# A change to a kernel

A Trainium2 kernel in Tile. Each change is traced through the code before it is run; then its result is given, and at the end why.

## The inputs

From the reference program:

~~~python
D_MODEL = 1024
BATCH = 1
SEQ = 512
DEPTH = 2
N_MIXERS = 2
RMS_EPS = 1e-6
GM_CHUNK = 128
GM_WIDTH = 2 * D_MODEL
GM_GROUPS = 8
GM_GROUP_DIM = GM_WIDTH // GM_GROUPS
RET_QK_DIM = 256
RET_HEADS = D_MODEL // RET_QK_DIM
RET_V_DIM = 2 * D_MODEL // RET_HEADS
RET_CHUNK = 128
ROPE_BASE = 10000.0
D_FF = 4 * D_MODEL
N_A = (DEPTH + 1) // 2
N_B = DEPTH // 2
kernel_name = "hybrid_gmlp_retention_trunk"
_drawn_inputs = setup_inputs
def setup_inputs(seed: int = 0) -> dict:
    key = jax.random.key(seed)
    ks = jax.random.split(key, 16)
    f32 = jnp.float32
    nrm = lambda k, shape, scale: jax.random.normal(k, shape, f32) * scale
    return {
        "x": nrm(ks[0], (BATCH, SEQ, D_MODEL), 1.0),
        "norm_mix_g": 1.0 + nrm(ks[1], (DEPTH, D_MODEL), 0.02),
        "norm_ffn_g": 1.0 + nrm(ks[2], (DEPTH, D_MODEL), 0.02),
        "a_w_in": nrm(ks[3], (N_A, D_MODEL, 2 * GM_WIDTH), D_MODEL ** -0.5),
        "a_b_in": nrm(ks[4], (N_A, 2 * GM_WIDTH), 0.02),
        "a_v_norm_g": 1.0 + nrm(ks[5], (N_A, GM_WIDTH), 0.02),
        "a_w_s": nrm(ks[6], (N_A, GM_GROUPS, GM_CHUNK, GM_CHUNK), GM_CHUNK ** -0.5),
        "a_b_s": 1.0 + nrm(ks[7], (N_A, GM_GROUPS, GM_CHUNK), 0.02),
        "a_w_out": nrm(ks[8], (N_A, GM_WIDTH, D_MODEL), GM_WIDTH ** -0.5),
        "b_w_in": nrm(ks[9], (N_B, D_MODEL, 2 * RET_HEADS * (RET_QK_DIM + RET_V_DIM)), D_MODEL ** -0.5),
        "b_head_norm_g": 1.0 + nrm(ks[10], (N_B, RET_HEADS * RET_V_DIM), 0.02),
        "b_w_out": nrm(ks[11], (N_B, RET_HEADS * RET_V_DIM, D_MODEL), (RET_HEADS * RET_V_DIM) ** -0.5),
        "mlp_w1": nrm(ks[12], (DEPTH, D_MODEL, D_FF), D_MODEL ** -0.5),
        "mlp_w2": nrm(ks[13], (DEPTH, D_FF, D_MODEL), D_FF ** -0.5),
        "final_norm_g": 1.0 + nrm(ks[14], (D_MODEL,), 0.02),
    }
def setup_inputs(seed=0):
    import zlib
    import numpy as np
    out = dict(_drawn_inputs(seed))
    spreads = {}
    factors = {'a_b_in': 2.947,
     'a_v_norm_g': 16.573,
     'a_b_s': 18.127,
     'b_head_norm_g': 147.601,
     'final_norm_g': 23.462,
     'norm_ffn_g': 4.578}
    for name, (base, spread) in spreads.items():
        noise = np.random.default_rng([zlib.crc32(name.encode()), seed]).standard_normal(out[name].shape)
        drawn = base * np.exp(spread * noise) if base else spread * noise
        out[name] = __import__('jax').numpy.asarray(drawn.astype(out[name].dtype))
    for name, factor in factors.items():
        out[name] = (out[name] * factor).astype(out[name].dtype)
    return out
~~~

## The kernel

This version passes the check below. Parts that the changes do not touch are left out, as marked.

~~~python
from contextlib import ExitStack
import numpy as np
import concourse.bass as bass
import concourse.tile as tile
from concourse import mybir
from concourse.masks import make_identity
from concourse._compat import with_exitstack
F32 = mybir.dt.float32
F32R = mybir.dt.float32r
I32 = mybir.dt.int32
AF = mybir.ActivationFunctionType
ALU = mybir.AluOpType
PSUM = bass.MemoryType.PSUM
P = 128
T = 512
D = 1024
KD = D // P
NT = T // P
FF = 4096
GW = 2048
H = 4
DK = 256
DV = 512
EPS = 1e-6
GELU_C = 0.7978845608028654
GELU_K = 0.044715
# ... lines 27 to 37 stand in the diff
        raw = Raw(w[rows[0] : rows[1], c : c + 256].rearrange("(k p) n -> p k n", p=P))
        for i in range(2):
            out.append(Piece(raw, (slice(None), slice(None), slice(i * P, (i + 1) * P)), [P, 8, P]))
    return out
def pieces_t(w, rows, cols, parts=1):
    out = []
    for r in range(rows[0], rows[1], 512):
        raw = Raw(w[r : r + 512, cols[0] : cols[1]].rearrange("(k p) n -> p k n", p=P), parts)
        for i in range(2):
            out.append(Piece(raw, (slice(None), slice(2 * i, 2 * i + 2), slice(None)), [P, 2, 512]))
    return out
def pieces_o(w, rows, cols):
    out = []
    for c in range(cols[0], cols[1], 512):
        raw = Raw(w[rows[0] : rows[1], c : c + 512].rearrange("(k p) n -> p k n", p=P))
        for i in range(2):
            out.append(Piece(raw, (slice(None), slice(None), slice(i * 256, (i + 1) * 256)), [P, 4, 256]))
    return out
@with_exitstack
def trunk(ctx, tc, x, norm_mix_g, norm_ffn_g, a_w_in, a_b_in, a_v_norm_g, a_w_s, a_b_s, a_w_out,
          b_w_in, b_head_norm_g, b_w_out, mlp_w1, mlp_w2, final_norm_g, trig, decay, out):
    nc = tc.nc
# ... lines 60 to 70 stand in the diff
        return work.tile([P, T], F32, tag=tag, name=name, bufs=bufs)
    def zt(name):
        return tmp(name, "z", 4)
    def z2t(name):
        return tmp(name, "z2", 4)
    def acc(name):
        return psum.tile([P, 512], F32, tag="acc", name=name, bufs=6)
    def mis(name):
        return psum.tile([P, 512], F32, tag="mis", name=name, bufs=2)
    def f32(ap):
        return ap.bitcast(F32)
    ident = keep.tile([P, P], F32, name="ident")
    onesr = keep.tile([P, P], F32R, name="onesr")
    rows = keep.tile([P, P], F32, name="rows")
    rows2 = keep.tile([16, P], F32, name="rows2")
    gT = keep.tile([P, 80], F32, name="gT")
    wide = keep.tile([P, D], F32, name="wide")
    rbc, r2bc = wide[:, 0:T], wide[:, T:D]
    r4 = keep.tile([P, NT], F32, name="r4")
    rh4 = keep.tile([P, NT], F32, name="rh4")
    vgh = keep.tile([P, 16], F32, name="vgh")
    ssqv = keep.tile([P, NT, 4], F32, name="ssqv")
    rs4 = keep.tile([P, NT], F32, name="rs4")
    r2 = keep.tile([P, NT], F32, name="r2")
    ssf = keep.tile([P, NT, 2], F32, name="ssf")
    ms0 = keep.tile([P, NT], F32, name="ms0")
# ... lines 97 to 104 stand in the diff
        norm_mix_g.rearrange("l (k p) -> (l k) p", p=P),
        norm_ffn_g.rearrange("l (k p) -> (l k) p", p=P),
        a_v_norm_g.rearrange("l (k p) -> (l k) p", p=P),
        b_head_norm_g.rearrange("l (k p) -> (l k) p", p=P),
        a_b_in[0:1, 0:GW].rearrange("l (k p) -> (l k) p", p=P),
    ]
    nc.scalar.dma_start(out=rows2, in_=vecs[0])
    nc.scalar.copy(out=onesr, in_=rows)
    MIX, FFN, VG, HG, BU = 0, 16, 32, 48, 64
# ... lines 114 to 132 stand in the diff
                nc.gpsimd.dma_start(out=r.tile, in_=src, accum_op=ALU.add)
            pos["raw"] += 1
    def prep_tiles(i):
        p = order[i]
        p.hi = wts.tile(p.shape, F32R, tag="wH", name=f"wH{i}", bufs=4)
        p.lo = wts.tile(p.shape, F32R, tag="wL", name=f"wL{i}", bufs=3)
    def prep(upto, low=None):
# ... lines 140 to 155 stand in the diff
    def advance():
        for g in list(pending):
            if next(g, "end") == "end":
                pending.remove(g)
    def flush():
        while pending:
            advance()
    def refill():
        n = pos["done"]
        prep(n + (LOOK if n >= 4 else 1), n + (LOOK - 1 if n >= 4 else 1))
# ... lines 166 to 173 stand in the diff
    def mm3(ps, ah, al, bh, bl, start, stop, resumed=False):
        for i, (a, b) in enumerate(((ah, bh), (ah, bl), (al, bh))):
            nc.tensor.matmul(ps, lhsT=a, rhs=b, start=start and i == 0, stop=stop and i == 2, skip_group_check=resumed)
    state = {}
# ... lines 178 to 184 stand in the diff
    def squares(k, gcol):
        if k == 0:
            state["ssq"] = tmp(f"ssq{gcol}", "ssq", 1)
            nc.scalar.activation(state["ssq"], xT[k], AF.Square)
        else:
            sq = tmp(f"sq{gcol}_{k}", "sq")
            nc.scalar.activation(sq, xT[k], AF.Square)
            nc.gpsimd.tensor_tensor(out=state["ssq"], in0=state["ssq"], in1=sq, op=ALU.add)
    def rsqrt(dst, a, n, name):
        y, t = [work.tile([P, n], F32, tag=f"rs{i}_{n}", name=f"{name}_{i}", bufs=2) for i in range(2)]
        nc.vector.tensor_scalar(out=t.bitcast(I32), in0=a.bitcast(I32), scalar1=1, scalar2=None, op0=ALU.logical_shift_right)
        nc.vector.tensor_scalar(out=y.bitcast(I32), in0=t.bitcast(I32), scalar1=-1.0, scalar2=float(0x5F3759DF - (1 << 31)), op0=ALU.mult, op1=ALU.add)
        for i in range(3):
            nc.vector.tensor_mul(t, y, y)
            nc.vector.scalar_tensor_tensor(out=t, in0=t, scalar=0.5, in1=a, op0=ALU.mult, op1=ALU.mult)
            nc.vector.scalar_tensor_tensor(out=dst if i == 2 else y, in0=t, scalar=1.5, in1=y, op0=ALU.subtract, op1=ALU.mult)
# ... lines 201 to 205 left out
    def split(src, name, low=nc.vector):
        tag = "uz" if src.shape[1] == T else "small"
        hi, lo = [work.tile(list(src.shape), F32R, tag=tag, name=f"{name}_{i}", bufs=2) for i in range(2)]
        nc.scalar.copy(out=hi, in_=src)
        low.tensor_tensor(out=lo, in0=src, in1=f32(hi), op=ALU.subtract)
        return hi, lo
    def stats(ssq, dst, scale, name):
        hi, lo = split(ssq, f"st_{name}", nc.gpsimd)
        yield
        ps = mis(f"st_{name}")
        nc.tensor.matmul(ps, lhsT=onesr, rhs=hi, start=True, stop=False)
        nc.tensor.matmul(ps, lhsT=onesr, rhs=lo, start=False, stop=True)
        own = tmp(f"own_{name}", "uz")
        a = work.tile([P, NT], F32, tag="ms", name=f"ms_{name}", bufs=2)
        nc.vector.tensor_tensor(out=by_token(own), in0=by_token(ps), in1=diag_mask, op=ALU.mult)
# ... lines 221 to 226 left out
        for part in split(src, f"sp_{name}"):
# ... lines 228 to 231 left out
        ps = mis(f"bc_{name}")
        nc.tensor.matmul(ps, lhsT=onesr, rhs=d[0], start=True, stop=False)
        nc.tensor.matmul(ps, lhsT=onesr, rhs=d[1], start=False, stop=True)
        nc.scalar.copy(out=dst, in_=ps)
# ... lines 236 to 244 left out
    def mm_o(p, t, ps, bH, bL):
        ts = slice(t * P, (t + 1) * P)
        for k in range(4):
            mm3(ps, p.hi[:, k, ts], p.lo[:, k, ts], bH[:, k, :], bL[:, k, :], k == 0, k == 3)
    def feat(p, bufs, evac, name, behind=None, bank=acc):
        def run(p):
            ps = bank(name)
            mm_f(p, ps, *bufs(), range(8), 7)
            advance()
            refill()
            if behind:
                behind()
            launch(evac(ps))
        step(run, p)
    def feat_late(p, q, evacs, name):
        def run(p, q):
            pa, pb = acc(f"{name}a"), acc(f"{name}b")
            flush()
            for r, ps in ((p, pa), (q, pb)):
                mm_f(r, ps, hH, hL, range(7), 7)
            for r, ps in ((p, pa), (q, pb)):
                mm_f(r, ps, hH, hL, [7], 7)
            advance()
            refill()
            launch(evacs[0](pa))
            launch(evacs[1](pb))
        step(run, p, q)
    def tokens(plist, bufs, evac, name, behind=None, last=None):
        accs = {}
        behind = behind or {}
        def one(i):
            def run(p):
                if i == 0:
                    for n in range(NT):
                        accs[n] = acc(f"{name}_{n}")
                aH, aL = bufs()
                for n in range(NT):
                    s = slice(n * P, (n + 1) * P)
                    for k in range(2):
                        kk = 2 * i + k
                        mm3(accs[n], aH[kk][:, s], aL[kk][:, s], p.hi[:, k, :], p.lo[:, k, :], kk == 0, kk == 7)
                advance()
                refill()
                if i in behind:
                    behind[i]()
                if i == 3:
                    for n in range(NT):
                        launch(evac(n, accs[n]))
            return run
        for i, p in enumerate(plist[:2] if last else plist):
            step(one(i), p)
        if last:
            step(lambda *ps: last(bufs, accs, evac, *ps), *plist[2:])
    def hs():
        return hH, hL
    win = a_w_in[0]
    v_raw, gu, yH, yL, bx = {}, {}, {}, {}, {}
    xr2 = [big([P, 2, NT, 256], F32, f"xr{b}") for b in range(2)]
    xb = x.rearrange("o (n p) d -> p (o n) d", p=P)
    def load_x(b, h=None):
        s = slice(0, 256) if h is None else slice(h * P, (h + 1) * P)
        nc.sync.dma_start(out=xr2[b // 2][:, b % 2, :, s], in_=xb[:, :, b * 256 + s.start : b * 256 + s.stop])
    def load_a():
        bx["v"] = big([P, GW], F32, "bvb")
        nc.sync.dma_start(out=bx["v"], in_=a_b_in[0, GW : 2 * GW].partition_broadcast(P))
        bx["ws"] = big([P, 2, 8, P], F32, "ws")
        nc.sync.dma_start(out=bx["ws"][:, 0], in_=a_w_s[0].rearrange("g t s -> t g s"))
    def columns(src, lo, hi):
        n = hi - lo
        ps = mis(f"g_t{lo}")
        nc.tensor.transpose(ps[:, 0:n], src[0:n, :], ident[0:n, 0:n])
        nc.vector.tensor_copy(gT[:, lo:hi], ps[:, 0:n])
    def x_chunk(k, first=None):
        ps = (mis, acc)[k // 2 % 2](f"xt{k}")
# ... lines 319 to 324 stand in the diff
            first[1]()
            nc.vector.scalar_tensor_tensor(out=hL[k], in0=ps, scalar=g, in1=f32(hH[k]), op0=ALU.mult, op1=ALU.subtract)
            nc.scalar.copy(out=xT[k], in_=ps)
        else:
            nc.scalar.copy(out=xT[k], in_=ps)
            norm_split(k, MIX)
    def ws_prep():
        w = bx["ws"]
        for i in range(2):
            ps = mis(f"wst{i}")
            for g in range(4):
                nc.tensor.transpose(ps[:, g * P : (g + 1) * P], w[:, 0, 4 * i + g, :], ident)
            nc.scalar.copy(out=w[:, 1, 4 * i : 4 * i + 4, :], in_=ps.rearrange("p (g t) -> p g t", t=P))
# ... lines 338 to 340 left out
        nc.gpsimd.tensor_scalar(out=bsh, in0=bsh, scalar1=0.5, scalar2=None, op0=ALU.mult)
        nc.gpsimd.tensor_scalar(out=vgh, in0=gT[:, VG : VG + 16], scalar1=0.5, scalar2=None, op0=ALU.mult)
    def gelu2(dst, z, z2):
        nc.vector.scalar_tensor_tensor(out=z2, in0=z2, scalar=1.0 / GELU_K, in1=z, op0=ALU.add, op1=ALU.mult)
        nc.scalar.activation(z2, z2, AF.Tanh, scale=GELU_C * GELU_K)
        yield
        nc.vector.scalar_tensor_tensor(out=dst, in0=z2, scalar=1.0, in1=z, op0=ALU.add, op1=ALU.mult)
    def evac_v(j):
        def ev(n, ps):
            if n == 0:
                v_raw[j] = big([P, NT, 512], F32, f"v{j}")
            z, z2 = zt(f"vz{j}_{n}"), z2t(f"vs{j}_{n}")
            nc.vector.scalar_tensor_tensor(out=z, in0=ps, scalar=r4[:, n : n + 1], in1=bx["v"][:, j * 512 : (j + 1) * 512], op0=ALU.mult, op1=ALU.add)
            nc.scalar.activation(z2, z, AF.Square)
            yield
            yield from gelu2(v_raw[j][:, n, :], z, z2)
            nc.scalar.activation(z2, v_raw[j][:, n, :], AF.Square, accum_out=ssqv[:, n, j : j + 1])
        return ev
# ... lines 359 to 370 left out
    def evac_u(f):
        def ev(ps):
            j, c = f // 4, f % 4
            if c == 0:
                gu[j] = big([P, 4, T], F32, f"gu{j}")
            z, z2 = zt(f"uz{f}"), z2t(f"us{f}")
            nc.vector.tensor_mul(z, ps, rbc)
            nc.scalar.activation(z, z, AF.Identity, bias=gT[:, BU + f : BU + f + 1])
            nc.scalar.activation(z2, z, AF.Square)
            yield
            yield from gelu2(gu[j][:, c, :], z, z2)
        return ev
    def gate(f):
        j, c, g = f // 4, f % 4, f // 2
        ps = mis(f"sg{f}")
        for n in range(NT):
            nc.tensor.matmul(ps[:, n * P : (n + 1) * P], lhsT=v_raw[j][:, n, c * P : (c + 1) * P], rhs=bx["ws"][:, 1, g, :], start=True, stop=True)
        def gen():
            if c == 0:
                yH[j] = big([P, 4, T], F32R, f"yH{j}")
                yL[j] = big([P, 4, T], F32R, f"yL{j}")
            s = zt(f"sg{f}")
            nc.vector.scalar_tensor_tensor(
# ... lines 394 to 397 left out
                op0=ALU.mult,
                op1=ALU.add,
            )
            nc.gpsimd.tensor_tensor(out=s, in0=s, in1=gu[j][:, c, :], op=ALU.mult)
            yield
            nc.scalar.copy(out=yH[j][:, c, :], in_=s)
            yield
            nc.vector.tensor_sub(out=yL[j][:, c, :], in0=s, in1=f32(yH[j][:, c, :]))
        launch(gen())
    def evac_x(gcol=None, scaled=False):
        def ev(i, ps):
            if scaled:
                t = tmp(f"xs{i}", "uz")
                nc.vector.tensor_mul(t, ps, r2bc)
                nc.vector.tensor_add(xT[i], xT[i], t)
            else:
                nc.vector.tensor_add(xT[i], xT[i], ps)
# ... lines 415 to 428 stand in the diff
                    if behind:
                        behind()
                ev(2 * i + t, ps)
        step(run, p)
    def nxt(g, times=1):
        return lambda: [next(g, None) for _ in range(times)]
    nrm = norm("mix0")
    vl = [pieces_t(win, (0, D), (GW + 512 * j, GW + 512 * (j + 1)), parts=4 if j == 0 else 1) for j in range(4)]
    accs0 = {}
    def two_chunks(i):
        prep(i + 2)
        for k in (2 * i + 2, 2 * i + 3):
            x_chunk(k)
        for k in (2 * i, 2 * i + 1):
            squares(k, MIX)
    def v0(i):
        def run(p):
            if i == 0:
                for n in range(NT):
                    accs0[n] = acc(f"v0_{n}")
            if i in (1, 2):
                two_chunks(i)
            for k in range(2):
# ... lines 452 to 454 left out
                if i == 3:
                    prep(5 + k)
                    if k == 0:
                        squares(6, MIX)
                        squares(7, MIX)
                    next(nrm)
                wh, wl = p.hi[:, k, :], p.lo[:, k, :]
                for j, (h, w) in enumerate(((hH, wh), (hH, wl), (hL, wh))):
# ... lines 463 to 494 left out
    do(lambda: v_scale(2))
# ... lines 496 to 501 left out
    do(advance)
    for i in range(4):
        O(1, i, 8 + i)
        if i == 2:
            do(lambda: v_scale(3))
# ... lines 507 to 510 left out
    do(flush)
    for i in range(4):
        O(3, i)
    aH, aL = {}, {}
    def evac_a(q, i):
        def ev(ps):
            b = 2 * q + i // 4
            if i % 4 == 0:
                aH[b] = big([P, 4, T], F32R, f"aH{q}_{i}")
                aL[b] = big([P, 4, T], F32R, f"aL{q}_{i}")
            h, l = aH[b][:, i % 4, :], aL[b][:, i % 4, :]
            r, s = zt(f"r{i}"), z2t(f"rr{i}")
            nc.scalar.activation(r, ps, AF.Relu)
            nc.scalar.activation(s, r, AF.Square)
            nc.vector.tensor_mul(h, r, r)
            yield
            nc.vector.tensor_sub(out=l, in0=s, in1=f32(h))
        return ev
    def acts(q):
# ... lines 530 to 563 stand in the diff
    tab, qk, vv, pp, oo, gt = {}, {}, {}, {}, {}, {}
    POFF = [0, 512, 896, 1152]
    def load_b():
        tab["t"] = big([P, 4, T], F32, "trg")
        nc.sync.dma_start(out=tab["t"][:, 0:2, :], in_=trig)
        tab["d"] = big([P, H, T], F32, "dec")
        nc.sync.dma_start(out=tab["d"], in_=decay)
    def trig_scaled():
        for i in range(2):
            nc.vector.tensor_mul(tab["t"][:, 2 + i, :], tab["t"][:, i, :], rbc)
    def rope(h, which, pa, pb):
        cos, sin = tab["t"][:, 2, :], tab["t"][:, 3, :]
        if which == 0:
            qk[h] = (big([P, 4, T], F32R, f"qkH{h}"), big([P, 4, T], F32R, f"qkL{h}"))
        m = [zt(f"m{h}{which}{i}") for i in range(4)]
# ... lines 579 to 582 left out
        nc.gpsimd.tensor_tensor(out=m[0], in0=m[0], in1=m[1], op=ALU.subtract)
        nc.gpsimd.tensor_tensor(out=m[2], in0=m[2], in1=m[3], op=ALU.add)
        yield
        for i, mm in ((0, m[0]), (1, m[2])):
            hi, lo = qk[h][0][:, 2 * which + i, :], qk[h][1][:, 2 * which + i, :]
            nc.scalar.copy(out=hi, in_=mm)
            nc.vector.tensor_sub(out=lo, in0=mm, in1=f32(hi))
    def qk_unit(h, behind=None):
        behind = behind or {}
        for which in range(2):
            c0 = (QW, KW)[which] + h * DK
            pl = pieces_f(bw, (0, D), (c0, c0 + DK))
            got = []
            def evac(ps, which=which, got=got):
                got.append(ps)
                return rope(h, which, *got) if len(got) == 2 else iter(())
            for i in range(2):
                feat(pl[i], hs, evac, f"qk{h}{which}{i}", behind.get(2 * which + i))
    def evac_vv(h):
        def ev(n, ps):
            if n == 0:
                vv[h] = (big([P, NT, DV], F32R, f"vvH{h}"), big([P, NT, DV], F32R, f"vvL{h}"))
            hi, lo = vv[h][0][:, n, :], vv[h][1][:, n, :]
            nc.scalar.activation(hi, ps, AF.Copy, scale=r4[:, n : n + 1])
            nc.vector.scalar_tensor_tensor(out=lo, in0=ps, scalar=r4[:, n : n + 1], in1=f32(hi), op0=ALU.mult, op1=ALU.subtract)
            return iter(())
        return ev
    def scores(h, j):
# ... lines 611 to 614 left out
        ps = mis(f"sc{h}{j}")
# ... lines 616 to 618 left out
        def gen():
            pm = tmp(f"pm{h}{j}", "sq")
            hi, lo = pp[h][0][:, POFF[j] : POFF[j] + n], pp[h][1][:, POFF[j] : POFF[j] + n]
# ... lines 622 to 626 left out
    def av(h, c):
# ... lines 628 to 630 left out
        ph, pl = pp[h]
        ps = mis(f"av{h}{c}")
# ... lines 633 to 666 left out
    def evac_g(h, c):
        def ev(ps):
            if c == 0:
                gt[h] = big([P, 4, T], F32, f"gt{h}")
            z, s = zt(f"gz{h}{c}"), z2t(f"gs{h}{c}")
            nc.vector.tensor_mul(z, ps, rbc)
            nc.scalar.activation(s, z, AF.Sigmoid)
            yield
            nc.vector.tensor_mul(gt[h][:, c, :], z, s)
        return ev
    def v_unit(h, behind=None):
        tokens(pieces_t(bw, (0, D), (VW + h * DV, VW + (h + 1) * DV)), hs, evac_vv(h), f"vv{h}", behind)
    def g_unit(h, behind):
        pl = pieces_f(bw, (0, D), (GWT + h * DV, GWT + (h + 1) * DV))
        for i in range(4):
            feat(pl[i], hs, evac_g(h, i), f"g{h}_{i}", behind.get(i))
    def o_unit(h, gcol=None, behind=None):
        behind = behind or {}
        pl = pieces_o(b_w_out[0], (h * DV, (h + 1) * DV), (0, D))
# ... lines 686 to 701 left out
    o_unit(0, behind=finish_head(1))
# ... lines 703 to 712 left out
        ps = mis(f"tt{c}{n}")
        for k in range(4):
            nc.tensor.transpose(ps[:, k * P : (k + 1) * P], xT[4 * c + k][:, n * P : (n + 1) * P], ident)
        nc.scalar.copy(out=xtok[c][:, n, :], in_=ps)
    nrm_f1 = norm("ffn1")
    def s2():
        next(nrm_f1, None)
        nc.vector.tensor_mul(r2, r4, r4)
    def evac_last(q, c):
        def ev(n, ps):
            xv = xtok[c][:, n, :]
            nc.vector.scalar_tensor_tensor(out=xv, in0=ps, scalar=r2[:, n : n + 1], in1=xv, op0=ALU.mult, op1=ALU.add)
            if q == 3:
                nc.scalar.activation(tmp(f"fsq{c}{n}", "sq"), xv, AF.Square, accum_out=ssf[:, n, c : c + 1])
                if c == 0:
                    nc.vector.tensor_scalar(out=ms0[:, n : n + 1], in0=ssf[:, n, 0:1], scalar1=1.0 / D, scalar2=EPS, op0=ALU.mult, op1=ALU.add)
                nc.gpsimd.tensor_tensor(out=xv, in0=xv, in1=wide[:, 512 * c : 512 * (c + 1)], op=ALU.mult)
            return iter(())
# ... lines 731 to 752 left out
    def ends(bufs, accs, evac, *ps):
        aH, aL = bufs()
# ... lines 755 to 777 left out
    def evac_n(q, i):
        def ev(ps):
            b = 2 * q + i // 4
            if i % 4 == 0:
                aF[b] = big([P, 4, T], F32, f"aF{q}_{i}")
            a = aF[b][:, i % 4, :]
            if "rbc" in state:
                r = zt(f"r{i}")
                nc.vector.scalar_tensor_tensor(out=r, in0=ps, scalar=0.0, in1=rbc, op0=ALU.max, op1=ALU.mult)
                nc.scalar.activation(a, r, AF.Square)
                return
            nc.scalar.activation(a, ps, AF.Relu)
            while "rbc" not in state:
                yield
            nc.vector.tensor_mul(a, a, rbc)
            nc.scalar.activation(a, a, AF.Square)
            yield
        return ev
    def seven(q):
        w = mlp_w2[1]
        def part(i, j):
            r, c = 1024 * q + 512 * i, 512 * j
            return w[r : r + 512, c : c + 512].rearrange("(k p) n -> p k n", p=P)
        t1 = Raw(part(0, 0), adds=[part(0, 1)])
        t2 = Raw(part(1, 1), adds=[part(1, 1)], over=t1)
        t4 = Raw(part(1, 0), adds=[part(1, 0)], over=t2)
        wraws = [Raw(part(0, 0)), t1, Raw(part(1, 0)), t2, Raw(part(1, 1)), Raw(part(0, 1), adds=[part(1, 1)]), t4]
        pl = [[Piece(r, (slice(None), slice(2 * i, 2 * i + 2), slice(None)), [P, 2, 512]) for i in range(2)] for r in wraws]
        lo_t, hi_t = slice(0, T // 2), slice(T // 2, T)
        sums, parts, banks = {}, {}, {}
        def block(h, ts, c):
            return aF[2 * q + h][:, 2 * c : 2 * c + 2, ts]
        def half(v):
            return v.rearrange("p (k t) -> p k t", t=T // 2)
        def make(s):
            def src(c):
# ... lines 814 to 828 left out
            for c in range(2):
                v = src(c)
                hi, lo = sp[:, 0, 2 * c : 2 * c + 2, :], sp[:, 1, 2 * c : 2 * c + 2, :]
# ... lines 832 to 835 left out
        OUT = [((0, 0), ALU.add), ((1, 1), ALU.add), ((0, 0), ALU.add), ((0, 1), ALU.subtract), ((0, 1), ALU.add), ((1, 1), ALU.subtract), ((1, 0), ALU.add)]
        def one(s, i):
            def run(p):
                bk = BANK[s]
                if i == 0 and s in FIRST:
                    banks[bk] = [acc(f"sm{q}{bk}{t}") for t in range(2)]
                sp = parts[s]
                for t in range(2):
                    ts = slice(t * P, (t + 1) * P)
                    for k in range(2):
                        kk = 2 * i + k
                        mm3(banks[bk][t], sp[:, 0, kk, ts], sp[:, 1, kk, ts], p.hi[:, k, :], p.lo[:, k, :], s in FIRST and kk == 0, kk == 3, True)
                advance()
                refill()
                if i == 0 and s < 6:
                    make(s + 1)
                if i == 1:
                    (m, n), op = OUT[s]
                    for t in range(2):
                        xv = xtok[n][:, 2 * m + t, :]
                        nc.vector.tensor_tensor(out=xv, in0=xv, in1=banks[bk][t], op=op)
            return run
        return (lambda: make(0)), [lambda s=s: [step(one(s, i), pl[s][i]) for i in range(2)] for s in range(7)]
    def got_rbc():
        next(nrm_f1, None)
        state["rbc"] = True
    tt = {2: [(0, 0), (0, 1)], 3: [(0, 2)], 4: [(0, 3)], 5: [(1, 0)], 6: [(1, 1)], 7: [(1, 2), (1, 3)]}
    norms = {2: nxt(nrm_f1), 3: s2, 4: nxt(nrm_f1), 5: got_rbc}
    def behind_up0(i):
        for a in tt.get(i, []):
            to_tokens(*a)
        if i in norms:
            norms[i]()
    def load_gain():
# ... lines 870 to 876 stand in the diff
    for q in range(3):
        pl = pieces_f(mlp_w1[1], (0, D), (1024 * (q + 1), 1024 * (q + 2)))
        first, products = seven(q)
        do(first)
        for i in range(8):
            feat(pl[i], hs, evac_n(q + 1, i) if q < 2 else evac_a(3, i), f"up1{q + 1}_{i}", bank=mis)
            if i < 7:
                products[i]()
    do(load_gain)
# ... lines 886 to 897 stand in the diff
    load_a()
    warm = mis("warm")
    for _ in range(5):
        nc.tensor.matmul(warm[:, 0:P], lhsT=ident, rhs=ident, start=True, stop=True)
    columns(rows2, 0, 16)
# ... lines 903 to 919 stand in the diff
_OUTS = [((1, T, D), "float32")]
def _tables():
    f = np.float32
    lin = np.arange(DK // 2, dtype=f) * f(1.0 / (DK // 2 - 1))
    lin[-1] = 1.0
    inv = f(1.0) / np.power(10000.0, lin.astype(np.float64)).astype(f)
    ang = (np.arange(T, dtype=f)[:, None] * inv[None, :]).astype(np.float64)
    trig = np.stack([np.cos(ang).T, np.sin(ang).T], axis=1).astype(f)
    lg = np.log((f(1.0) - f(2.0) ** (f(-5.0) - np.arange(H, dtype=f))).astype(f)).astype(np.float64)
    diff = np.arange(T)[None, :] - np.arange(P)[:, None]
# ... lines 930 to 932 left out
def kernel(**inputs):
# ... lines 934 to 940 left out
    for name, a in given:
        a = np.ascontiguousarray(a)
        arrays[f"in_{name}_dram"] = a
        args.append(nc.dram_tensor(f"in_{name}_dram", a.shape, mybir.dt.from_np(a.dtype), kind="ExternalInput").ap())
    for i, (shape, dtype) in enumerate(_OUTS):
        dt = mybir.dt.from_np(np.dtype(dtype))
        args.append(nc.dram_tensor(f"out_{i}_dram", shape, dt, kind="ExternalOutput").ap())
# ... lines 948 to 952 left out
~~~

## The check

Each version is built for the chip and then run in the instruction-level simulator with its race detector on. The run must end, and the outputs must be finite and agree with the reference within bounds. A version can fail by a data race, a semaphore race, a deadlock, NaN or inf, wrong values, a read of memory that it has not written, or a refusal by the build. The simulator fills memory that was never written with NaN and refuses most reads of bytes that still belong to an earlier tile. Tile gives a tile its slot at its first write; tiles of one tag take their slots in the order in which the code first writes them, while other ready work may be reordered; a deadlock over slots is found when the kernel is built.

## Change 1, to the kernel above

~~~diff
--- before.py
+++ after.py
@@ -27,11 +27,16 @@
 class Raw:
     def __init__(self, src, parts=1, adds=(), over=None):
         self.src, self.parts, self.tile, self.done = src, parts, None, 0
-        self.adds, self.over, self.split = adds, over, 0
+        self.adds, self.over, self.next, self.slot, self.split, self.uses = adds, over, None, None, 0, 0
+        if over is not None:
+            over.next = self
+    def free(self):
+        return self.split >= self.uses and (self.next is None or self.next.free())
 class Piece:
-    def __init__(self, raw, view, shape):
-        self.raw, self.view, self.shape = raw, view, shape
-        self.hi = self.lo = None
+    def __init__(self, raw, view, shape, raws=(), make=None, over=None):
+        self.raws, self.view, self.shape = [raw, *raws], view, shape
+        self.make, self.over = make, over
+        self.src = self.hi = self.lo = None
 def pieces_f(w, rows, cols):
     out = []
     for c in range(cols[0], cols[1], 256):
@@ -60,11 +65,11 @@
     ctx.enter_context(tc.manual_schedule())
     keep = ctx.enter_context(tc.tile_pool(name="keep", bufs=1))
     wts = ctx.enter_context(tc.tile_pool(name="wts", bufs=3))
-    bigp = ctx.enter_context(tc.tile_pool(name="bigp", bufs=14))
+    bigp = ctx.enter_context(tc.tile_pool(name="bigp", bufs=16))
     work = ctx.enter_context(tc.tile_pool(name="work", bufs=2))
     psum = ctx.enter_context(tc.tile_pool(name="psum", bufs=6, space=PSUM))
     LOOK = 3
-    ahead = {"raws": 2}
+    extra = []
     def big(shape, dt, name):
         return bigp.tile(shape, dt, tag="big", name=name)
     def tmp(name, tag, bufs=2):
@@ -97,8 +102,7 @@
     keep.tile([P, 320], F32, name="fill")
     xT2 = [big([P, 4, T], F32, f"xT{b}") for b in range(2)]
     xT = [xT2[k // 4][:, k % 4, :] for k in range(KD)]
-    hH = [keep.tile([P, T], F32R, name=f"hH{k}") for k in range(KD)]
-    hL = [keep.tile([P, T], F32R, name=f"hL{k}") for k in range(KD)]
+    hH, hL = [None] * KD, [None] * KD
     make_identity(nc, ident)
     nc.gpsimd.memset(rows, 1.0)
     vecs = [
@@ -114,19 +118,35 @@
     order, steps, raws, pending = [], [], [], []
     pos = {"raw": 0, "piece": 0, "low": 0, "done": 0}
     def load_part(r):
-        if r.tile is None:
-            r.tile = big([P] + list(r.src.shape[1:]), F32, f"raw{raws.index(r)}")
         s = r.src.shape[1] // r.parts
         i = r.done
         nc.sync.dma_start(out=r.tile[:, i * s : (i + 1) * s, :], in_=r.src[:, i * s : (i + 1) * s, :])
         r.done += 1
-    def load_raws(upto):
-        while pos["raw"] < min(upto, len(raws)):
+    def place(r):
+        a, shape, name = raws.index(r), [P] + list(r.src.shape[1:]), f"raw{raws.index(r)}"
+        if r.next is not None:
+            return big(shape, F32, name)
+        used = [x.slot for x in raws[:a] if x.slot is not None and not x.free()]
+        if used.count("own") < 2:
+            r.slot = "own"
+            return wts.tile(shape, F32, tag="raw", name=name, bufs=2)
+        for i, t in enumerate(extra):
+            if i not in used:
+                r.slot = i
+                return t.rearrange("p (a b) -> p a b", a=shape[1])
+        return None
+    def load_raws():
+        while pos["raw"] < len(raws):
             r = raws[pos["raw"]]
             if r.over is not None:
-                if r.over.split < 2:
+                if r.over.split < r.over.uses:
                     return
                 r.tile, r.done = r.over.tile, r.parts
+            elif r.tile is None:
+                t = place(r)
+                if t is None:
+                    return
+                r.tile = t
             while r.done < r.parts:
                 load_part(r)
             for src in r.adds:
@@ -140,16 +160,25 @@
         low = upto if low is None else low
         while pos["piece"] < min(upto, len(order)):
             p = order[pos["piece"]]
-            load_raws(raws.index(p.raw) + ahead["raws"])
+            if p.over is not None:
+                lower(order.index(p.over) + 1)
+            while any(raws.index(r) >= pos["raw"] for r in p.raws):
+                load_raws()
+                if any(raws.index(r) >= pos["raw"] for r in p.raws):
+                    lower(pos["low"] + 1)
             prep_tiles(pos["piece"])
-            nc.scalar.copy(out=p.hi, in_=p.raw.tile[p.view])
+            p.src = p.make() if p.make else p.raws[0].tile[p.view]
+            nc.scalar.copy(out=p.hi, in_=p.src)
             pos["piece"] += 1
+        lower(low)
+    def lower(low):
         while pos["low"] < min(low, len(order)):
             p = order[pos["low"]]
-            nc.vector.tensor_sub(out=p.lo, in0=p.raw.tile[p.view], in1=f32(p.hi))
-            p.raw.split += 1
+            nc.vector.tensor_sub(out=p.lo, in0=p.src, in1=f32(p.hi))
+            for r in p.raws:
+                r.split += 1
             pos["low"] += 1
-            load_raws(raws.index(p.raw) + ahead["raws"])
+            load_raws()
     def launch(g):
         if next(g, "end") != "end":
             pending.append(g)
@@ -166,8 +195,9 @@
     def step(fn, *ps):
         for p in ps:
             order.append(p)
-            if p.raw not in raws:
-                raws.append(p.raw)
+            raws.extend(r for r in p.raws if r not in raws)
+            for r in p.raws:
+                r.uses += 1
         steps.append((fn, ps))
     def do(fn):
         step(lambda: fn())
@@ -178,7 +208,13 @@
     def norm_chunk(k, gcol):
         norm_split(k, gcol)
         squares(k, gcol)
+    def fresh_h(k):
+        if k % 4 == 0:
+            for h, n in ((hH, "hH"), (hL, "hL")):
+                t = big([P, 4, T], F32R, f"{n}{k}")
+                h[k : k + 4] = [t[:, i, :] for i in range(4)]
     def norm_split(k, gcol):
+        fresh_h(k)
         g = gT[:, gcol + k : gcol + k + 1]
         nc.vector.tensor_scalar_mul(hH[k], xT[k], g)
         nc.vector.scalar_tensor_tensor(out=hL[k], in0=xT[k], scalar=g, in1=f32(hH[k]), op0=ALU.mult, op1=ALU.subtract)
@@ -319,6 +355,7 @@
         for n in range(NT):
             nc.tensor.transpose(ps[:, n * P : (n + 1) * P], xr2[k // 4][:, k // 2 % 2, n, (k % 2) * P : (k % 2 + 1) * P], ident)
         if first:
+            fresh_h(k)
             g = gT[:, MIX + k : MIX + k + 1]
             first[0]()
             nc.vector.tensor_scalar_mul(hH[k], ps, g)
@@ -415,14 +452,15 @@
             if gcol is not None:
                 norm_chunk(i, gcol)
         return ev
-    def out_piece(p, i, h, name, gcol=None, before=None, behind=None):
-        ev = evac_x(gcol)
+    def out_piece(p, i, h, name, gcol=None, before=None, behind=None, act=None, bank=acc, scaled=False):
+        ev = evac_x(gcol, scaled)
+        hi, lo = act or (yH, yL)
         def run(p):
             if before:
                 before()
             for t in range(2):
-                ps = acc(f"{name}{h}_{i}{t}")
-                mm_o(p, t, ps, yH[h], yL[h])
+                ps = bank(f"{name}{h}_{i}{t}")
+                mm_o(p, t, ps, hi[h], lo[h])
                 if t == 1:
                     advance()
                     refill()
@@ -530,34 +568,151 @@
         def get():
             return tuple([d[j][:, c, :] for j in (2 * q, 2 * q + 1) for c in range(4)] for d in (aH, aL))
         return get
-    def up(l, q, behind=None, late=False):
-        pl = pieces_f(mlp_w1[l], (0, D), (1024 * q, 1024 * (q + 1)))
+    HT = T // 2
+    hb, sums = {}, {}
+    def half(v):
+        return v.rearrange("p (k t) -> p k t", t=HT)
+    def halves(gcol):
+        hn = [big([P, 4, T], F32, f"hn{gcol}_{c}") for c in range(2)]
+        def part(c, j, l):
+            return hn[c][:, 2 * j : 2 * j + 2, l * HT : (l + 1) * HT]
+        for c in range(2):
+            for j in range(2):
+                for u in range(2):
+                    k = 4 * j + 2 * c + u
+                    nc.vector.scalar_tensor_tensor(out=hn[c][:, 2 * j + u, :], in0=xT[k], scalar=gT[:, gcol + k : gcol + k + 1], in1=rbc, op0=ALU.mult, op1=ALU.mult)
+                yield
+        def block(name, c, v, sign=1.0):
+            if c == 0:
+                hb[name] = big([P, 2, 4, HT], F32R, f"hb{gcol}_{name}")
+            hi, lo = [hb[name][:, i, 2 * c : 2 * c + 2, :] for i in range(2)]
+            if sign == 1.0:
+                nc.scalar.copy(out=hi, in_=v)
+                nc.vector.tensor_sub(out=lo, in0=v, in1=f32(hi))
+            else:
+                nc.scalar.activation(hi, v, AF.Copy, scale=sign)
+                nc.vector.scalar_tensor_tensor(out=lo, in0=v, scalar=sign, in1=f32(hi), op0=ALU.mult, op1=ALU.subtract)
+        for c in range(2):
+            block("n11", c, part(c, 0, 0), -1.0)
+            yield
+        for c in range(2):
+            nc.vector.tensor_sub(out=part(c, 0, 0), in0=part(c, 0, 0), in1=part(c, 0, 1))
+            block("t1", c, part(c, 0, 0))
+            yield
+        for c in range(2):
+            nc.vector.tensor_add(out=part(c, 0, 0), in0=part(c, 0, 0), in1=part(c, 1, 1))
+            block("t2", c, part(c, 0, 0))
+            yield
+        for c in range(2):
+            block("21", c, part(c, 1, 0))
+            yield
+        for c in range(2):
+            nc.vector.tensor_sub(out=part(c, 0, 1), in0=part(c, 0, 1), in1=part(c, 1, 1))
+            block("t3", c, part(c, 0, 1))
+            yield
+        for c in range(2):
+            block("22", c, part(c, 1, 1))
+            yield
+        for c in range(2):
+            nc.vector.tensor_sub(out=part(c, 1, 0), in0=part(c, 1, 0), in1=part(c, 0, 0))
+            block("t4", c, part(c, 1, 0))
+            yield
+    def seven_f(w, c0, evac, name):
+        f = [Raw(w[:, c0 + 256 * i : c0 + 256 * (i + 1)].rearrange("(k p) n -> p k n", p=P)) for i in range(2)]
+        def part(i, j):
+            return f[i].tile[:, 4 * j : 4 * j + 4, :]
+        def add(slot, a, b):
+            def make():
+                if "t" not in sums:
+                    sums["t"] = big([P, 2, 4, HT], F32, "sums")
+                t = sums["t"][:, slot]
+                nc.vector.tensor_add(out=t, in0=part(*a), in1=t if b is None else part(*b))
+                return t
+            return make
+        def piece(i, j):
+            return Piece(f[i], (slice(None), slice(4 * j, 4 * j + 4), slice(None)), [P, 4, HT])
+        def total(a, b, slot=0, over=None):
+            return Piece(f[0], None, [P, 4, HT], raws=[f[1]], make=add(slot, a, b), over=over)
+        s1 = total((1, 0), (1, 1))
+        s2 = total((0, 0), None, over=s1)
+        s4 = total((0, 1), None, over=s2)
+        plan = [("a", piece(0, 0), "n11"), ("c", s1, "t1"), ("a", s2, "t2"), ("b", piece(0, 1), "21"),
+                ("a", total((0, 0), (1, 0), 1), "t3"), ("c", s4, "22"), ("a", piece(1, 1), "t4")]
+        banks, kept = {}, {}
+        def snap(key, bank, scale=1.0):
+            kept[key] = z2t(f"{name}{key}")
+            nc.scalar.activation(kept[key], banks[bank], AF.Copy, scale=scale)
+        def quarter(i, l, bank, key, op):
+            z = zt(f"{name}z{i}{l}")
+            nc.vector.tensor_tensor(out=z, in0=banks[bank], in1=kept[key], op=op)
+            launch(evac(i, l, z, False))
+        then = [lambda: snap("s", "a", -1.0), lambda: snap("e", "c"), lambda: snap("v", "a"),
+                lambda: quarter(0, 0, "b", "s", ALU.add), lambda: quarter(1, 1, "a", "e", ALU.subtract),
+                lambda: quarter(0, 1, "c", "v", ALU.subtract), lambda: launch(evac(1, 0, banks["a"], True))]
+        def one(n):
+            bank, _, hname = plan[n]
+            def run(p):
+                first = bank not in banks
+                if first:
+                    banks[bank] = acc(f"{name}{bank}")
+                h = hb[hname]
+                for u in range(2):
+                    us = slice(u * P, (u + 1) * P)
+                    for k in range(4):
+                        mm3(banks[bank][:, u * HT : (u + 1) * HT], p.hi[:, k, us], p.lo[:, k, us], h[:, 0, k, :], h[:, 1, k, :],
+                            first and u == 0 and k == 0, k == 3, True)
+                advance()
+                refill()
+                then[n]()
+            return run
+        return [lambda n=n: step(one(n), plan[n][1]) for n in range(7)]
+    def evac_a7(b):
+        def ev(i, l, v, in_psum):
+            if b not in aH:
+                aH[b] = big([P, 4, T], F32R, f"aH{b}")
+                aL[b] = big([P, 4, T], F32R, f"aL{b}")
+            h, lo = [d[b][:, 2 * i : 2 * i + 2, l * HT : (l + 1) * HT] for d in (aH, aL)]
+            r, s = zt(f"ar{b}{i}{l}") if in_psum else v, z2t(f"as{b}{i}{l}")
+            nc.scalar.activation(r, v, AF.Relu)
+            nc.scalar.activation(s, r, AF.Square)
+            nc.vector.tensor_mul(h, half(r), half(r))
+            yield
+            nc.vector.tensor_sub(out=lo, in0=half(s), in1=f32(h))
+        return ev
+    def down_b(b, gcol=None, scaled=False, behind=None):
+        pl = pieces_o(mlp_w2[0], (512 * b, 512 * (b + 1)), (0, D))
         behind = behind or {}
-        i = 0
-        if late:
-            feat_late(pl[0], pl[1], (evac_a(q, 0), evac_a(q, 1)), f"up{l}{q}")
-            i = 2
-        while i < 8:
-            feat(pl[i], hs, evac_a(q, i), f"up{l}{q}_{i}", behind.get(i))
-            i += 1
-    def down(l, q, gcol=None):
-        pl = pieces_f(mlp_w2[l], (1024 * q, 1024 * (q + 1)), (0, D))
-        ev = evac_x(gcol, True)
-        do(flush)
-        for i in range(8):
-            def evac(ps, i=i):
-                ev(i, ps)
-                return iter(())
-            feat(pl[i], acts(q), evac, f"dn{l}{q}_{i}")
+        return [lambda i=i: out_piece(pl[i], i, b, "dn", gcol, act=(aH, aL), bank=mis, scaled=scaled, behind=behind.get(i)) for i in range(4)]
     nrm_f0 = norm("ffn0", square=True)
-    up(0, 0, {2: nxt(nrm_f0), 3: nxt(nrm_f0, 2), 5: nxt(nrm_f0)}, late=True)
-    up(0, 1)
-    down(0, 0)
-    up(0, 2)
-    down(0, 1)
-    up(0, 3)
-    down(0, 2)
-    down(0, 3, gcol=MIX + 8)
+    h7 = halves(FFN)
+    build = nxt(h7)
+    pl = pieces_f(mlp_w1[0], (0, D), (0, 1024))
+    feat_late(pl[0], pl[1], (evac_a(0, 0), evac_a(0, 1)), "up00")
+    do(nxt(nrm_f0))
+    for i in (2, 3):
+        feat(pl[i], hs, evac_a(0, i), f"up00_{i}", nxt(nrm_f0))
+    do(flush)
+    do(lambda: extra.append(big([P, 2048], F32, "more0")))
+    dn = down_b(0, scaled=True, behind={1: build, 2: build})
+    for i in range(4):
+        feat(pl[4 + i], hs, evac_a(0, 4 + i), f"up00_{4 + i}", (lambda: (next(nrm_f0, None), nxt(h7, 4)())) if i == 0 else build if i < 3 else None)
+        dn[i]()
+    do(flush)
+    do(lambda: extra.append(big([P, 2048], F32, "more1")))
+    dn = down_b(1, scaled=True, behind={0: nxt(h7, 3), 1: nxt(h7, 3), 2: nxt(h7, 2)})
+    for b in range(2, 8):
+        x7 = seven_f(mlp_w1[0], 512 * b, evac_a7(b), f"up0{b}")
+        for m in "d0d1xxd2xxd3xxx" if b == 2 else "xxd0xxd1xxd2xd3":
+            if m == "x":
+                x7.pop(0)()
+                if b == 2 and len(x7) > 4:
+                    do(build)
+            elif m != "d":
+                dn[int(m)]()
+        dn = down_b(b, gcol=MIX + 8 if b == 7 else None)
+    do(lambda: (flush(), sums.clear(), hb.clear(), extra.clear(), load_b()))
+    for d in dn:
+        d()
     bw = b_w_in[0]
     QW, KW, VW, GWT = 0, H * DK, 2 * H * DK, 2 * H * DK + H * DV
     nrm1 = norm("mix1")
@@ -870,7 +1025,7 @@
         nc.sync.dma_start(out=wide, in_=final_norm_g.partition_broadcast(P))
         nc.vector.tensor_scalar_mul(wide, wide, 0.125)
     pl = pieces_f(mlp_w1[1], (0, D), (0, 1024))
-    do(lambda: ahead.update(raws=4))
+    do(lambda: extra.append(big([P, 2048], F32, "more2")))
     feat_late(pl[0], pl[1], (evac_n(0, 0), evac_n(0, 1)), "up10")
     for i in range(2, 8):
         feat(pl[i], hs, evac_n(0, i), f"up10_{i}", lambda i=i: behind_up0(i))
@@ -886,12 +1041,13 @@
     down_t(3)
     for h in range(2):
         load_x(0, h)
+        raws[0].tile = raws[0].tile or place(raws[0])
         load_part(raws[0])
     load_x(1)
     load_part(raws[0])
     load_part(raws[0])
     load_x(2)
-    load_raws(2)
+    load_raws()
     load_x(3)
     for i in range(1, 5):
         nc.sync.dma_start(out=rows[(i - 1) * 16 : i * 16, :], in_=vecs[i])
@@ -903,17 +1059,13 @@
     prep_tiles(0)
     for k in range(2):
         p = order[0]
-        x_chunk(k, [lambda: nc.scalar.copy(out=p.hi[:, k, :], in_=p.raw.tile[:, k, :]),
-                    lambda: nc.vector.tensor_sub(out=p.lo[:, k, :], in0=p.raw.tile[:, k, :], in1=f32(p.hi[:, k, :]))])
-    pos["piece"] = pos["low"] = 1
-    loaded_b = False
+        x_chunk(k, [lambda: nc.scalar.copy(out=p.hi[:, k, :], in_=p.raws[0].tile[:, k, :]),
+                    lambda: nc.vector.tensor_sub(out=p.lo[:, k, :], in0=p.raws[0].tile[:, k, :], in1=f32(p.hi[:, k, :]))])
+    pos["piece"] = pos["low"] = raws[0].split = 1
     for fn, ps in steps:
         pos["done"] += len(ps)
         fn(*ps)
         refill()
-        if pos["done"] >= 100 and not loaded_b:
-            load_b()
-            loaded_b = True
     flush()
 _INS = ["x", "norm_mix_g", "norm_ffn_g", "a_w_in", "a_b_in", "a_v_norm_g", "a_w_s", "a_b_s", "a_w_out",
         "b_w_in", "b_head_norm_g", "b_w_out", "mlp_w1", "mlp_w2", "final_norm_g"]
~~~

### Trace

1. Hunks in order.
- `Raw` gains `next`, `slot`, `uses`, `free()`; `Piece` gains a raws list, `make` and `over`.
- `bigp` goes from 14 to 16 slots of 8 KiB; `extra` replaces `ahead`.
- `hH`/`hL` leave `keep` for `big` tiles made by `fresh_h`.
- `place` puts raws in tag `raw` (2 slots), in an `extra` tile or, for chained raws, in `big`.
- `prep` is split into `prep` and `lower`; `step` counts uses.
- `x_chunk` calls `fresh_h`; `out_piece` takes `act`, `bank`, `scaled`.
- `up`/`down` are replaced by `halves`, `seven_f`, `evac_a7`, `down_b` and a new layer-0 FFN schedule.
- `ahead.update` becomes `more2`; the start-up loads change; `load_b` moves.

2. Space. `keep` loses 16 tiles of 2 KiB, 32768 bytes. `bigp` gains 2 × 8192 = 16384 and tag `raw` gains 2 × 8192 = 16384. The change is 0 bytes. `[P, 2, 4, HT]` F32 is 2048 elements, 8192 bytes, so `sums` and `hb` fit a slot. `[P, 4, HT]` is 4 KiB, like `[P, 8, P]`.

3. Start-up. `raws[0].tile = raws[0].tile or place(raws[0])` places raw0 as "own" once, and four `load_part` calls fill its 4 parts. `load_raws()` then advances, places raw1 as "own", and returns at raw2 because two are used and `extra` is empty. `raws[0].split = 1` counts the hand-made piece 0. Lowering piece 1 makes split 2 = uses 2, so raw2 loads before piece 4 needs it.

4. Can `lower(pos["low"] + 1)` reach a piece with no `src`? That needs every prepped piece lowered and the next raw still blocked. In a layer-0 product, `f[0]` and `f[1]` are held and one or two down raws come beside them; the slots are 2 own + 2 extra = 4. Uses are 6 for `f[0]` and 5 for `f[1]`, and both reach them by the seventh piece, ahead of the next pair's need. In `seven(q)`, t2 waits only for t1's two splits, which forced lowering supplies. It does not get there.

5. Slots wL (3) and wH (4). After `done` = n the hi pieces are n..n+2. Forced lowering gives at most lo n..n+2, three tiles, and piece n-1's matmuls are emitted before `refill()`. For s2, `lower(order.index(p.over) + 1)` needs only lo n. It fits.

6. Is a sum overwritten early? Slot 0 holds s1, then s2 (over s1), then s4 (over s2), each lowered first by the `over` line. The next block's s1 has no `over`, but several pieces lie after s4 while low trails by one. Slot 1 is written once per block. Code order is right, and Tile adds the waits.

7. Algebra, with W_ij = `part(i, j)` and H_jl. `hn[c]` holds k = 4j+2c+u, so `hb` rows 2c+u match weight k.
- x0: a = -W00H00, s = W00H00.
- x1: c = e = (W10+W11)(H00-H01).
- x2: a += (W00+W10+W11)(H00-H01+H11), v = a.
- x3: b = W01H10; b+s = W00H00+W01H10, correct.
- x4: a += (W00+W10)(H01-H11); a-e = W10H01+W11H11, correct.
- x5: c += (W00+W01+W10+W11)H11; c-v = W00H01+W01H11, correct.
- x6: a += W11(H10-H00+H01-H11), which leaves W10H00+W11H10, correct.

8. PSUM. The start flag is set only for `first and u == 0 and k == 0`. The Trainium skill's PSUM page says this clears the bits of the whole bank over the written quadrants, so the u=1 columns find clear bits and overwrite; later pieces add. Three `acc` banks per block out of 6; the down pieces use `mis`, 2. `quarter` reads one PSUM operand and one SBUF operand, which is legal on VectorE. `snap` reads a bank between groups; Tile orders that.

9. `halves` has 4 + 14 = 18 yields. Calls: 4 behind feat 4, then 1+1 from feats 5 and 6 and 1+1 from dn[1], dn[2], making 8 (n11, t1 built). For b = 2: d0 3 (11), d1 3 (14), x0 and x1 one each (16), d2 2 (18). x0 needs n11, x1 needs t1, x2 comes after d2. Every block exists before its matmul. The four hn segments read `xT` inside feat 4, before dn[0] adds to it, so they see the pre-FFN value.

10. Does `rbc` hold r by then? `nrm_f0` is advanced by the `do`, feats 2 and 3, and feat 4: four calls, equal to the old 1+2+1, with `next(nrm_f0, None)` before `nxt(h7, 4)()`. The body of `norm` is left out, so whether `square=True` also leaves r in `rbc` cannot be read.

11. Scaling. Blocks 0 and 1 use unscaled h with `scaled=True` (r²). Blocks 2 to 7 use h·r and `scaled=False`. relu² makes these agree.

12. Big slots, live tiles at each first write.
- Feats 4..7 with dn(0): xT 2, h 4, a0 2, a1 2, hn 2, more0 1, hb 2 = 15.
- After dn0[3], h and a0 are dead: xT 2, a1 2, hn 2, hb 2, more 2 = 10. Then `sums`, t2, 21, t3, 22, t4 bring 16 at t4.
- At x3 hn is dead: 14, plus `aH2`, `aL2` = 16. a1 ends at d3.
- Middle b: xT 2, hb 7, more 2, sums 1, a(b-1) 2, a(b) 2 = 16. a(b-2) ended at the previous block's d3.
- End: xT 2, a7 2, more 2, trig and decay 2, new h 4 = 12.
It closes with no slot spare.

13. Other phases. While `ahead["raws"]` was 2, the old code kept two or three raws in `big`, since prepping the first piece of raw r+1 allocates r+2 before r is lowered. Other tiles were thus about 11 or 12 of 14; adding 4 h tiles gives 15 or 16 of 16. Lines 463 to 494 and the retention lines are left out, so this is not a full count.

14. z2 tag (4). s, e, v are held from x0..x2; as00 is the fourth at x3. At x4 kept s is dead and `advance()` has finished as00; as11, as01, as10 each take a freed slot in turn. The tag never needs a fifth.

15. Activations before use. Each `evac_a7` generator has one yield, finished by the next `advance()`. After x6 the next step is d3 (or x0 of b = 3), before d0 reads `aH[b]`. Block 7 is flushed first. `aH[b]` slice 2i+u is feature 512b+256i+128u, matching `pieces_o` rows 512b.

16. Fresh h. `hs()` returns the lists at run time and `fresh_h` fills them in place at k = 0 and 4. k = 0 goes through the `first` branch with its own call. `load_b` runs before b = 7's down pieces, hence before `trig_scaled`. The views of `extra` are `[P, 8, 256]` or `[P, 4, 512]`, both 2048 elements.

17. Weighing. No fault was found. The riskiest access is the first write of the seventh `hb` block and then of `aL[b]`, each taking the 16th slot; it closes because hn's last read is in d2 and a(b-1)'s in d3. What remains open is the unseen `norm` body (wrong values if `rbc` is not r) and slot counts in the left-out phases (deadlock). The forecast is a pass.

Verdict before the run: it passes the check (chance of passing: 77 in 100).

### Result

The version passed the check. It also gave the right result on a Trainium2 chip.

## Why change 1 passed

A near version deadlocked:

~~~text
DeadlockException: Deadlock detected!
Tile aH6_4492 (needed by I-4497, InstTensorTensor from kernel.py::678) is waiting for a slot of tag 'big' of pool 'bigp' (bufs=16); all of that tag's slots are held by aH5_4115, aL5_4116, dec_4192, hb16_21_2834, hb16_22_2917, hb16_n11_2628, hb16_t1_2708, hb16_t2_2828, hb16_t3_2876, hb16_t4_2987, more0_2466, more1_2790, sums_2822, trg_4190, xT0_87, xT1_88.
Tile raw52_4595 (needed by I-4596, InstDMACopy from kernel.py::123) is waiting for a slot of tag 'raw' of pool 'wts' (bufs=2); all of that tag's slots are held by raw47_4153, raw50_4456.
[cut]
~~~

From that version to this one:

~~~diff
--- before.py
+++ after.py
@@ -694,7 +694,7 @@
     do(flush)
     do(lambda: extra.append(big([P, 2048], F32, "more0")))
-    dn = down_b(0, scaled=True, behind={0: nxt(h7, 2), 1: nxt(h7), 2: nxt(h7)})
+    dn = down_b(0, scaled=True, behind={1: build, 2: build})
     for i in range(4):
-        feat(pl[4 + i], hs, evac_a(0, 4 + i), f"up00_{4 + i}", nxt(nrm_f0) if i == 0 else nxt(h7, 2 if i == 1 else 1))
+        feat(pl[4 + i], hs, evac_a(0, 4 + i), f"up00_{4 + i}", (lambda: (next(nrm_f0, None), nxt(h7, 4)())) if i == 0 else build if i < 3 else None)
         dn[i]()
     do(flush)
@@ -711,5 +711,5 @@
                 dn[int(m)]()
         dn = down_b(b, gcol=MIX + 8 if b == 7 else None)
-    do(lambda: (flush(), sums.clear(), hb.clear(), extra.clear()))
+    do(lambda: (flush(), sums.clear(), hb.clear(), extra.clear(), load_b()))
     for d in dn:
         d()
@@ -1063,12 +1063,8 @@
                     lambda: nc.vector.tensor_sub(out=p.lo[:, k, :], in0=p.raws[0].tile[:, k, :], in1=f32(p.hi[:, k, :]))])
     pos["piece"] = pos["low"] = raws[0].split = 1
-    loaded_b = False
     for fn, ps in steps:
         pos["done"] += len(ps)
         fn(*ps)
         refill()
-        if pos["done"] >= 100 and not loaded_b:
-            load_b()
-            loaded_b = True
     flush()
 _INS = ["x", "norm_mix_g", "norm_ffn_g", "a_w_in", "a_b_in", "a_v_norm_g", "a_w_s", "a_b_s", "a_w_out",
~~~

Tile refuses a build when a first write needs a slot and every holder's release sits behind that write. The message shows the waiting tile and the holders of all the slots; that their releases sit behind the write is inferred. A tight place is tag `big`, 16 slots, in the layer-0 product blocks: xT 2, `hb` 7, `sums` 1, more 2, the previous block's aH/aL 2 and the new block's aH/aL 2 make exactly 16.

`load_b` adds `trg` and `dec`. In the near version `if pos["done"] >= 100 and not loaded_b` fired inside these blocks. Its message lists both among the 16 holders, with aH5, aL5, seven `hb16_*`, `sums`, more0, more1 and two xT, while aH6 waits. Without those two there are 14, and aH6 and aL6 fit. This version calls `load_b()` after block 7's products, once `flush()` has finished their evacuations, so `hb` and `sums` have had their last reads. The raw52 line is likely a consequence: held raws cannot be released past the stuck block.

The first hunk removes a second fault, which the deadlock hid. The near version's first `nxt(h7, 2)` ran behind piece 0 at t == 1, after `ev` had already added to `xT[0]`, so `hn` would take a changed value (not run). Now `nxt(h7, 4)()` runs behind feat 4, before `dn[0]`.

The trace in hindsight. The forecast was right. Step 12 decided it: its middle-block count, 2 + 7 + 2 + 1 + 2 + 2 = 16, matches the near message once `trg` and `dec` are exchanged for aH6 and aL6, and its end count places the two tables after the products. Step 9 (4 + 14 = 18 yields, 8 calls before block 2) and its reading of `xT` before `dn[0]` close the hidden fault. Step 10 rested on the left-out body of `norm`, and step 13 estimated slots for phases partly left out. The pass settles both doubts: no deadlock arose there, and the values agree with the reference.

To carry over. When a change fills a tag to its last slot in one phase, check that every allocation triggered by a progress counter, such as a preload, is in that phase's count or falls outside the phase; and check that work hung behind a step reads shared tiles before that step updates them.
